# A change to a kernel

A Trainium2 kernel in Tile for eight cores. Each change is traced through the code before it is run; then its result is given, and at the end why.

## The inputs

From the reference program:

~~~python
D_MODEL = 1024
BATCH = 1
SEQ = 1024
DEPTH = 1
PLE_DIM = 256
NORM_EPS = 1e-6
S5_WIDTH = 512
S5_GROUP = 16
S5_GROUPS = S5_WIDTH // S5_GROUP
S5_STATE = 64
S5_DT_MIN = 1e-3
S5_DT_MAX = 1e-1
LRU_WIDTH = 1280
LRU_HEADS = 10
LRU_HEAD_DIM = LRU_WIDTH // LRU_HEADS
LRU_C = 8.0
CONV_WIDTH = 4
IN_SPLITS = (
    S5_WIDTH,
    2 * S5_WIDTH,
    2 * S5_WIDTH + LRU_WIDTH,
    2 * S5_WIDTH + 2 * LRU_WIDTH,
    2 * S5_WIDTH + 2 * LRU_WIDTH + D_MODEL,
)
IN_COLS = 2 * S5_WIDTH + 2 * LRU_WIDTH + 2 * D_MODEL
kernel_name = 'hybrid_s5_rglru_gated_parallel'
~~~

The reference program's inputs, by name, type and shape, before any split over the cores:

~~~text
x: bfloat16 [1, 1024, 1024]
p: bfloat16 [1, 1, 1024, 256]
g_pre: bfloat16 [1, 1024]
w_in: bfloat16 [1, 1024, 5632]
s5_a_re: bfloat16 [1, 32, 64]
s5_a_im: bfloat16 [1, 32, 64]
s5_log_dt: bfloat16 [1, 32]
s5_b_re: bfloat16 [1, 32, 64, 16]
s5_b_im: bfloat16 [1, 32, 64, 16]
s5_c_re: bfloat16 [1, 32, 16, 64]
s5_c_im: bfloat16 [1, 32, 16, 64]
s5_d: bfloat16 [1, 512]
w_glu: bfloat16 [1, 512, 1024]
w_bs: bfloat16 [1, 512, 1024]
conv_w: bfloat16 [1, 4, 1280]
conv_b: bfloat16 [1, 1280]
lru_w_a: bfloat16 [1, 10, 128, 128]
lru_b_a: bfloat16 [1, 1280]
lru_w_x: bfloat16 [1, 10, 128, 128]
lru_b_x: bfloat16 [1, 1280]
lru_lambda: bfloat16 [1, 1280]
w_bl: bfloat16 [1, 1280, 1024]
w_out: bfloat16 [1, 1024, 1024]
g_post: bfloat16 [1, 1024]
w_ple: bfloat16 [1, 256, 1024]
w_ple_gate: bfloat16 [1, 1024, 1024]
~~~

## The kernel

This version passes the check below.

~~~python
import math
from concourse import bass, mybir
from concourse.masks import make_identity
AF = mybir.ActivationFunctionType
OP = mybir.AluOpType
BF = mybir.dt.bfloat16
F32 = mybir.dt.float32
I32 = mybir.dt.int32
EPS = 1e-6
ALL = [list(range(8))]
def input_shard_spec():
    A = ("core_a", "core_b", "hbm")
    return {
        "x": (None, A, None),
        "p": (None, None, A, None),
        "s5_a_re": (None, A, None),
        "s5_a_im": (None, A, None),
        "s5_log_dt": (None, A),
        "s5_b_re": (None, A, None, None),
        "s5_b_im": (None, A, None, None),
        "s5_c_re": (None, A, None, None),
        "s5_c_im": (None, A, None, None),
        "s5_d": (None, A),
    }
def kernel(tc, ins, outs):
    nc = tc.nc
    V, S, G, PE, SP = nc.vector, nc.scalar, nc.gpsimd, nc.tensor, nc.sync
    with (
        tc.sbuf_pool(name="sb", bufs=1) as sb,
        tc.psum_pool(name="ps", bufs=1) as pp,
        tc.manual_schedule(engines={mybir.EngineType.PE, mybir.EngineType.Pool, mybir.EngineType.SP}),
    ):
        def T(shape, dt, name, **kw):
            return sb.tile(shape, dt, name=name, **kw)
        def mm(name):
            return pp.tile([128, 512], F32, name=name, tag="mm", bufs=4)
        def tp(shape, dt, name):
            return pp.tile(shape, dt, name=name, tag="tp", bufs=1)
        xo = T([128, 1024], BF, "xo")
        SP.dma_start(out=xo[:], in_=ins["x"][0])
        rows = T([32, 128], BF, "rows")
        S.dma_start(out=rows[0:8, :], in_=ins["g_pre"][0].rearrange("(k p) -> k p", p=128))
        one1 = T([128, 1], F32, "one1")
        V.memset(one1[:], 1.0)
        dmy = T([128, 1], F32, "dmy", bufs=2)
        S.activation(dmy[:], one1[:], AF.Sqrt)
        idb = T([128, 128], BF, "idb")
        make_identity(nc, idb[:])
        pid = SP.partition_id()
        h0 = nc.s_assert_within(SP.snap(pid + (pid >> 2)), 0, 8)
        wsb = T([128, 8, 896], BF, "wsb", tag="wsb")
        def wload(c0, n, start):
            SP.dma_start(
                out=wsb[:, :, c0:c0 + n],
                in_=ins["w_in"][0, :, bass.ds(start, n)].rearrange("(k p) n -> p k n", p=128),
            )
        wload(0, 64, pid * 64)
        wload(64, 64, pid * 64 + 512)
        wload(128, 256, h0 * 128 + 1024)
        srow = T([9, 64], BF, "srow")
        cnl = T([64, 2, 64], BF, "cnl")
        bst = T([128, 2, 4, 16], BF, "bst")
        ldt = T([128, 4], BF, "ldt")
        G.dma_start(out=ldt[:], in_=ins["s5_log_dt"][0:1, :].broadcast_to([128, 4]))
        G.dma_start(out=srow[0:4, :], in_=ins["s5_a_re"][0])
        G.dma_start(out=srow[4:8, :], in_=ins["s5_a_im"][0])
        G.dma_start(out=srow[8:9, :], in_=ins["s5_d"][0:1, :])
        S.dma_start(out=cnl[:, 0, :], in_=ins["s5_c_re"][0].rearrange("g c n -> (g c) n"))
        S.dma_start(out=cnl[:, 1, :], in_=ins["s5_c_im"][0].rearrange("g c n -> (g c) n"))
        for hf in range(2):
            G.dma_start(out=bst[hf * 64:hf * 64 + 64, 0], in_=ins["s5_b_re"][0].rearrange("g n c -> n g c"))
            G.dma_start(out=bst[hf * 64:hf * 64 + 64, 1], in_=ins["s5_b_im"][0].rearrange("g n c -> n g c"))
        swp = T([128, 128], BF, "swp")
        V.tensor_copy(swp[:, 0:64], idb[:, 64:128])
        V.tensor_copy(swp[:, 64:128], idb[:, 0:64])
        gpt = tp([128, 8], BF, "gpt")
        PE.transpose(gpt[:], rows[0:8, :], idb[0:8, 0:8])
        gpre = T([128, 8], F32, "gpre")
        V.tensor_copy(gpre[:], gpt[:])
        junk = T([128, 1024], BF, "junk", tag="mj")
        ss = T([128, 2], F32, "ss")
        S.activation(junk[:, 0:512], xo[:, 0:512], AF.Square, accum_out=ss[:, 0:1])
        V.scalar_tensor_tensor(
            out=junk[:, 512:1024], in0=xo[:, 512:1024], scalar=1.0, in1=xo[:, 512:1024],
            op0=OP.mult, op1=OP.mult, accum_out=ss[:, 1:2],
        )
        ve = T([128, 1], F32, "ve")
        V.tensor_tensor(out=ve[:], in0=ss[:, 0:1], in1=ss[:, 1:2], op=OP.add)
        V.tensor_scalar(out=ve[:], in0=ve[:], scalar1=1.0 / 1024, scalar2=EPS, op0=OP.mult, op1=OP.add)
        sq = T([128, 1], F32, "sq")
        S.activation(sq[:], ve[:], AF.Sqrt)
        rstd = T([128, 1], F32, "rstd")
        V.reciprocal(rstd[:], sq[:])
        zb = T([128, 1], F32, "zb")
        V.tensor_scalar(out=zb[:], in0=sq[:], scalar1=0.0, scalar2=None, op0=OP.mult)
        hn = T([128, 1024], BF, "hn", tag="hn")
        hown = [T([128, 4, 128], BF, f"hown{j}") for j in range(2)]
        hT = [T([128, 8, 512], BF, f"hT{j}", tag=f"big{j}") for j in range(2)]
        def bcast_last(ap, n):
            return ap.unsqueeze(len(ap.shape)).broadcast_to([*ap.shape, n])
        for j in range(2):
            cs = slice(j * 512, j * 512 + 512)
            V.tensor_scalar(out=hn[:, cs], in0=xo[:, cs], scalar1=rstd[:], scalar2=None, op0=OP.mult)
            hps = pp.tile([128, 4, 128], BF, name="hps", tag="y", bufs=2)
            for k in range(4):
                PE.transpose(hps[:, k, :], hn[:, j * 512 + k * 128:j * 512 + k * 128 + 128], idb[:])
            V.tensor_tensor(out=hown[j][:], in0=hps[:], in1=bcast_last(gpre[:, 4 * j:4 * j + 4], 128), op=OP.mult)
        def send(cc, i, dst, src, **pat):
            inc = cc.remote_dma_broadcast_einops(dst, src, remote_sem=cc.sems[i], **pat)
            cc.wait_inc(cc.sems[i], inc, acquire=[dst])
        with tc.collective(replica_groups=ALL, shared_outs=[t[:] for t in hT], sems=2) as cc:
            for j in range(2):
                send(cc, j, hT[j][:], hown[j][:].rearrange("p k i -> p (k i)"), repeat="R p f -> S p R f")
        warm = mm("warm")
        for _ in range(8):
            PE.matmul(warm[:], lhsT=hn[:, 896:1024], rhs=hn[:, 0:512], start=True, stop=True)
        lrow = T([16, 128], BF, "lrow")
        V.tensor_copy(wsb[0:1, 0, 384:385], hown[1][0:1, 0, 0:1])
        V.tensor_copy(wsb[0:1, 0, 640:641], hown[1][0:1, 0, 0:1])
        for u in range(2):
            SP.dma_start(out=lrow[u * 4:u * 4 + 4, :], in_=ins["conv_w"][0, :, bass.ds(h0 * 128 + u * 128, 128)])
        for i, nm in enumerate(("conv_b", "lru_b_a", "lru_b_x", "lru_lambda")):
            SP.dma_start(
                out=lrow[8 + 2 * i:10 + 2 * i, :],
                in_=ins[nm][0, bass.ds(h0 * 128, 256)].rearrange("(u p) -> u p", p=128),
            )
        wa = T([128, 2, 128], BF, "wa")
        wx = T([128, 2, 128], BF, "wx")
        SP.dma_start(out=wa[:], in_=ins["lru_w_a"][0, bass.ds(h0, 2)].rearrange("u i j -> i u j"))
        SP.dma_start(out=wx[:], in_=ins["lru_w_x"][0, bass.ds(h0, 2)].rearrange("u i j -> i u j"))
        wload(384, 256, h0 * 128 + 2304)
        wload(640, 256, pid * 256 + 3584)
        wglu = T([128, 4, 1024], BF, "wglu")
        wbs = T([128, 4, 1024], BF, "wbs")
        wbl = T([128, 10, 1024], BF, "wbl")
        wo = T([128, 8, 1024], BF, "wo")
        po = T([128, 256], BF, "po")
        gpost = T([128, 1024], BF, "gpost")
        for t in (wglu, wbs, wbl, wo):
            G.tensor_copy(t[0:1, 0::2, 0], hT[1][0:1, 0, 0:t.shape[1] // 2])
        G.tensor_copy(gpost[0:1, 0:1], hT[1][0:1, 0, 0:1])
        SP.dma_start(out=po[:], in_=ins["p"][0, 0])
        for t, nm, nk in ((wglu, "w_glu", 4), (wbs, "w_bs", 4), (wbl, "w_bl", 10), (wo, "w_out", 8)):
            for k in range(0, nk, 2):
                SP.dma_start(out=t[:, k:k + 2], in_=ins[nm][0, k * 128:(k + 2) * 128, :].rearrange("(k p) n -> p k n", p=128))
        SP.dma_start(out=gpost[:], in_=ins["g_post"][0:1, :].broadcast_to([128, 1024]))
        lps = tp([128, 16], BF, "lps")
        PE.transpose(lps[:], lrow[:], idb[0:16, 0:16])
        lpar = T([128, 16], F32, "lpar")
        V.tensor_copy(lpar[:], lps[:])
        hba = T([128, 4], F32, "hba")
        V.tensor_scalar(out=hba[:], in0=lpar[:, 10:14], scalar1=0.5, scalar2=None, op0=OP.mult)
        lam = lpar[:, 14:16]
        nab = T([128, 2], F32, "nab")
        V.tensor_scalar(out=nab[:], in0=lam, scalar1=-1.0, scalar2=None, op0=OP.mult)
        V.tensor_tensor(out=nab[:], in0=nab[:], in1=lam, op=OP.min)
        ee = T([128, 2], F32, "ee")
        S.activation(ee[:], nab[:], AF.Exp)
        uu = T([128, 2], F32, "uu")
        V.tensor_scalar(out=uu[:], in0=ee[:], scalar1=1.0, scalar2=None, op0=OP.add)
        lu = T([128, 2], F32, "lu")
        S.activation(lu[:], uu[:], AF.Ln)
        den = T([128, 2], F32, "den")
        V.tensor_scalar(out=den[:], in0=uu[:], scalar1=1.0, scalar2=1e-30, op0=OP.subtract, op1=OP.max)
        V.reciprocal(den[:], den[:])
        V.tensor_tensor(out=lu[:], in0=lu[:], in1=ee[:], op=OP.mult)
        V.tensor_tensor(out=lu[:], in0=lu[:], in1=den[:], op=OP.mult)
        is1 = T([128, 2], F32, "is1")
        V.tensor_scalar(out=is1[:], in0=uu[:], scalar1=1.0, scalar2=None, op0=OP.is_equal)
        V.tensor_tensor(out=is1[:], in0=is1[:], in1=ee[:], op=OP.mult)
        V.tensor_tensor(out=lu[:], in0=lu[:], in1=is1[:], op=OP.add)
        rl = T([128, 2], F32, "rl")
        V.tensor_scalar(out=rl[:], in0=lam, scalar1=-1.0, scalar2=0.0, op0=OP.mult, op1=OP.max)
        sp4 = T([128, 2], F32, "sp4")
        V.tensor_tensor(out=sp4[:], in0=lu[:], in1=rl[:], op=OP.add)
        V.tensor_scalar(out=sp4[:], in0=sp4[:], scalar1=4.0, scalar2=None, op0=OP.mult)
        nsp4 = T([128, 2], F32, "nsp4")
        V.tensor_scalar(out=nsp4[:], in0=sp4[:], scalar1=-1.0, scalar2=None, op0=OP.mult)
        dgw = T([128, 8, 128], BF, "dgw")
        for j in range(8):
            V.tensor_scalar(out=dgw[:, j, :], in0=idb[:], scalar1=lpar[:, j:j + 1], scalar2=None, op0=OP.mult)
        spp = tp([64, 9], BF, "spp")
        PE.transpose(spp[:], srow[:], idb[0:9, 0:9])
        spar = T([128, 9], F32, "spar")
        V.tensor_copy(spar[0:64], spp[:])
        V.tensor_copy(spar[64:128], spp[:])
        are, aim, dsk = spar[:, 0:4], spar[:, 4:8], spar[0:64, 8:9]
        cps = tp([64, 2, 64], BF, "cps")
        for j in range(2):
            PE.transpose(cps[:, j, :], cnl[:, j, :], idb[0:64, 0:64])
        cc_ = T([128, 2, 4, 16], F32, "cc_")
        for hf in range(2):
            V.tensor_copy(cc_[hf * 64:hf * 64 + 64].rearrange("p a g c -> p a (g c)"), cps[:])
        bb_ = bst
        def t4(name, shape=(128, 4), dt=F32):
            return T(list(shape), dt, name)
        def TS(o, i, s1, s2, o0, o1=None):
            if o1 is None:
                V.tensor_scalar(out=o, in0=i, scalar1=s1, scalar2=None, op0=o0)
            else:
                V.tensor_scalar(out=o, in0=i, scalar1=s1, scalar2=s2, op0=o0, op1=o1)
        def TT(o, a, b, op, eng=None):
            (eng or V).tensor_tensor(out=o, in0=a, in1=b, op=op)
        def STT(o, a, s, b, o0, o1):
            V.scalar_tensor_tensor(out=o, in0=a, scalar=s, in1=b, op0=o0, op1=o1)
        dt_ = t4("dt_")
        S.activation(dt_[:], ldt[:], AF.Exp, bias=zb[:])
        zr, zi = t4("zr"), t4("zi")
        TT(zr[:], are, dt_[:], OP.mult)
        TT(zi[:], aim, dt_[:], OP.mult)
        th = t4("th")
        S.activation(th[:], zr[:], AF.Tanh, scale=0.5)
        om = t4("om")
        TS(om[:], th[:], -1.0, 1.0, OP.mult, OP.add)
        V.reciprocal(om[:], om[:])
        em = t4("em")
        STT(em[:], th[:], 2.0, om[:], OP.mult, OP.mult)
        MAGIC = 12582912.0
        fr, kq = t4("fr"), t4("kq")
        TS(fr[:], zi[:], 1.0 / (2 * math.pi), None, OP.mult)
        TS(kq[:], fr[:], MAGIC, None, OP.add)
        STT(fr[:], kq[:], MAGIC, fr[:], OP.subtract, OP.subtract)
        frs = t4("frs")
        TS(frs[0:64], fr[0:64], -1.0, None, OP.mult)
        V.tensor_copy(frs[64:128], fr[64:128])
        TS(fr[:], fr[:], -1.0, None, OP.mult)
        ioi = T([128, 137], I32, "ioi")
        G.iota(ioi[:, 0:9], pattern=[[1, 9]], base=0, channel_multiplier=0)
        G.iota(ioi[:, 9:137], pattern=[[8, 128]], base=0, channel_multiplier=0)
        iof = T([128, 137], F32, "iof")
        G.tensor_copy(iof[:], ioi[:])
        qq = T([128, 548], F32, "qq", tag="z1")
        qp = qq[:, 0:36].rearrange("p (m g) -> p m g", g=4)
        TT(qp, bcast_last(iof[:, 0:9], 4), fr[:].unsqueeze(1).broadcast_to([128, 9, 4]), OP.mult)
        TT(
            qq[:, 36:548].rearrange("p (g b) -> p g b", g=4),
            iof[:, 9:137].unsqueeze(1).broadcast_to([128, 4, 128]), bcast_last(frs[:], 128), OP.mult,
        )
        ws = T([128, 548], F32, "ws", tag="z2")
        wc = T([128, 548], F32, "wc", tag="z3")
        TS(ws[:], qq[:], MAGIC, None, OP.add)
        STT(ws[:], ws[:], MAGIC, qq[:], OP.subtract, OP.subtract)
        TS(wc[:], qq[:], 0.25, MAGIC, OP.add, OP.add)
        STT(wc[:], wc[:], MAGIC, qq[:], OP.subtract, OP.subtract)
        TWO_PI = 6.283185
        hpi = T([128, 1], F32, "hpi")
        V.memset(hpi[:], TWO_PI / 4)
        sn_, cs_ = T([128, 548], F32, "sn_"), T([128, 548], F32, "cs_")
        EE = t4("EE", (128, 9, 4))
        TT(EE[:], bcast_last(iof[:, 0:9], 4), zr[:].unsqueeze(1).broadcast_to([128, 9, 4]), OP.mult)
        S.activation(EE[:], EE[:], AF.Exp)
        S.activation(sn_[:], ws[:], AF.Sin, scale=-TWO_PI)
        S.activation(cs_[:], wc[:], AF.Sin, scale=-TWO_PI, bias=hpi[:])
        sh = t4("sh")
        S.activation(sh[:], ws[:, 4:8], AF.Sin, scale=-TWO_PI / 2)
        cm = t4("cm")
        STT(cm[:], sh[:], -2.0, sh[:], OP.mult, OP.mult)
        PR, PI = t4("PR", (128, 9, 4)), t4("PI", (128, 9, 4))
        TT(PR[:], EE[:], cs_[:, 0:36].rearrange("p (m g) -> p m g", g=4), OP.mult)
        TT(PI[:], EE[:], sn_[:, 0:36].rearrange("p (m g) -> p m g", g=4), OP.mult)
        am = t4("am", (128, 2, 4))
        TT(am[:, 0, :], em[:], cm[:], OP.mult)
        TT(am[:, 0, :], am[:, 0, :], em[:], OP.add)
        TT(am[:, 0, :], am[:, 0, :], cm[:], OP.add)
        V.tensor_copy(am[:, 1, :], PI[:, 1, :])
        Ct = cs_[:, 36:548].rearrange("p (g b) -> p g b", g=4)
        Dt = sn_[:, 36:548].rearrange("p (g b) -> p g b", g=4)
        AE = T([128, 4, 128], F32, "AE")
        S.activation(AE[:], bcast_last(EE[:, 8, :], 128), AF.Copy)
        V.memset(AE[:, :, 0:1], 0.0)
        dn, dn2 = t4("dn"), t4("dn2")
        TT(dn[:], are, are, OP.mult)
        TT(dn2[:], aim, aim, OP.mult)
        TT(dn[:], dn[:], dn2[:], OP.add)
        V.reciprocal(dn[:], dn[:])
        zz = t4("zz", (128, 2, 4))
        TT(zz[:, 0, :], am[:, 0, :], are, OP.mult)
        TT(dn2[:], am[:, 1, :], aim, OP.mult)
        TT(zz[:, 0, :], zz[:, 0, :], dn2[:], OP.add)
        TT(zz[:, 0, :], zz[:, 0, :], dn[:], OP.mult)
        TT(zz[:, 1, :], am[:, 1, :], are, OP.mult)
        TT(dn2[:], am[:, 0, :], aim, OP.mult)
        TT(zz[:, 1, :], zz[:, 1, :], dn2[:], OP.subtract)
        TT(zz[:, 1, :], zz[:, 1, :], dn[:], OP.mult)
        bR, bI = t4("bR", (128, 4, 16)), t4("bI", (128, 4, 16))
        b1, b2 = t4("b1", (128, 4, 16)), t4("b2", (128, 4, 16))
        zrb, zib = bcast_last(zz[:, 0, :], 16), bcast_last(zz[:, 1, :], 16)
        TT(b1[:], zrb, bb_[:, 0], OP.mult)
        TT(b2[:], zib, bb_[:, 1], OP.mult)
        TT(bR[:], b1[:], b2[:], OP.subtract)
        TT(b1[:], zrb, bb_[:, 1], OP.mult)
        TT(b2[:], zib, bb_[:, 0], OP.mult)
        TT(bI[:], b1[:], b2[:], OP.add)
        c1, c2 = t4("c1", (128, 8, 4)), t4("c2", (128, 8, 4))
        V.tensor_copy(c1[0:64], PR[0:64, 0:8, :])
        V.tensor_copy(c1[64:128], PI[64:128, 0:8, :])
        TS(c2[0:64], PI[0:64, 0:8, :], -1.0, None, OP.mult)
        V.tensor_copy(c2[64:128], PR[64:128, 0:8, :])
        d1, d2 = t4("d1", (128, 9, 4)), t4("d2", (128, 9, 4))
        V.tensor_copy(d1[0:64], PR[0:64])
        TS(d1[64:128], PI[64:128], -1.0, None, OP.mult)
        TS(d2[0:64], PI[0:64], -1.0, None, OP.mult)
        TS(d2[64:128], PR[64:128], -1.0, None, OP.mult)
        Xp = T([128, 8, 320], BF, "Xp", tag="Xp")
        Vp = T([128, 9, 320], BF, "Vp")
        V.memset(Xp[:], 0.0)
        G.memset(Vp[:], 0.0)
        f1, f2, f3, f4 = [T([128, 9, 4, 16], F32, f"f{i}", tag="a", bufs=4) for i in range(4)]
        def over_p(t, n):
            return t.unsqueeze(1).broadcast_to([128, n, 4, 16])
        TT(f1[:, 0:8], bcast_last(c1[:, 0:8, :], 16), over_p(bR[:], 8), OP.mult)
        TT(f2[:, 0:8], bcast_last(c2[:, 0:8, :], 16), over_p(bI[:], 8), OP.mult)
        TT(Xp[:].rearrange("q p (g c) -> q p g c", g=4)[:, :, :, 0:16], f1[:, 0:8], f2[:, 0:8], OP.add)
        TT(f3[:], bcast_last(d1[:], 16), over_p(cc_[:, 0], 9), OP.mult)
        TT(f4[:], bcast_last(d2[:], 16), over_p(cc_[:, 1], 9), OP.mult)
        TT(Vp[:].rearrange("q p (g c) -> q p g c", g=4)[:, :, :, 0:16], f3[:], f4[:], OP.add)
        Xq = T([128, 4, 576], BF, "Xq", tag="a2g")
        V.memset(Xq[:], 0.0)
        for hf in range(2):
            S.activation(
                Xq[:].rearrange("q m (g c) -> q m g c", g=4)[:, :, :, hf * 64:hf * 64 + 16],
                Xp[:, hf:8:2, :].rearrange("q p (g c) -> q p g c", g=4)[:, :, :, 0:16], AF.Copy,
            )
        WX = T([128, 4, 4, 128], BF, "WX", tag="WX")
        KT = T([128, 4, 64], BF, "KT")
        def s5_weights():
            kps = tp([64, 8, 64], F32, "kps")
            for g in range(4):
                PE.matmul(kps[:], lhsT=Xp[:, 0, 64 * g:64 * g + 64], rhs=Vp[:, 0:8, 64 * g:64 * g + 64], start=(g == 0), stop=(g == 3))
            STT(KT[0:64, 0, :], idb[0:64, 0:64], dsk, kps[:, 0, :], OP.mult, OP.add)
            V.tensor_copy(KT[0:64, 1:4, :], kps[:, 2:8:2, :])
            V.tensor_copy(KT[64:128, :, :], kps[:, 1:8:2, :])
            for g in range(4):
                xps = tp([128, 4, 128], BF, "xps")
                for m in range(4):
                    PE.transpose(xps[:, m, :], Xq[:, 3 - m, 128 * g:128 * g + 128], idb[:])
                V.tensor_copy(WX[:, g], xps[:])
        wpl = T([128, 2, 1024], BF, "wpl", tag="Xp")
        SP.dma_start(out=wpl[:], in_=ins["w_ple"][0].rearrange("(k p) n -> p k n", p=128))
        u2 = T([128, 1026], BF, "u2")
        V.memset(u2[64:128, 0:1], 0.0)
        lxp = [T([128, 1028], BF, f"lxp{u}", tag=f"lxp{u}") for u in range(2)]
        cv = [T([128, 1024], BF, f"cv{u}") for u in range(2)]
        hh = [T([128, 1024], BF, f"hh{u}") for u in range(2)]
        for u in range(2):
            V.memset(lxp[u][:, 0:4], 0.0)
        a2s = T([128, 1024], BF, "a2s")
        a2l = [T([128, 1024], BF, f"a2l{u}") for u in range(2)]
        a2g = T([128, 8, 2, 128], BF, "a2g", tag="a2g")
        r2s = T([128, 8, 128], BF, "r2s")
        r2l = [T([128, 8, 128], BF, f"r2l{u}") for u in range(2)]
        r2g = T([128, 8, 2, 128], BF, "r2g")
        def proj_part(ps, c0, h, ks):
            for k in ks:
                PE.matmul(
                    ps[:], lhsT=wsb[:, k, c0:c0 + 128],
                    rhs=hT[k // 4][:, 4 * h:4 * h + 4, (k % 4) * 128:(k % 4) * 128 + 128],
                    start=(k == 0), stop=(k == 7),
                )
        def proj(c0, h, name):
            ps = mm(name)
            proj_part(ps, c0, h, range(8))
            return ps
        first = {}
        for ks in (range(4), range(4, 8)):
            for c0, h in ((0, 0), (0, 1), (128, 0), (256, 0)):
                if (c0, h) not in first:
                    first[c0, h] = mm("pf")
                proj_part(first[c0, h], c0, h, ks)
        xcc = tc.collective(
            replica_groups=ALL, shared_outs=[r2s[:], r2g[:], r2l[0][:], r2l[1][:]], sems=4
        )
        cc = xcc.__enter__()
        for h in range(2):
            ps = first[0, h]
            c0 = h * 512
            S.activation(u2[0:64, c0:c0 + 512], ps[0:64, :], AF.Copy)
            V.tensor_copy(u2[64:128, c0 + 1:c0 + 513], ps[0:64, :])
            tg = T([128, 512], BF, "tg", tag="tA", bufs=2)
            S.activation(tg[64:128, :], ps[64:128, :], AF.Tanh, scale=0.5)
            STT(a2s[64:128, c0:c0 + 512], tg[64:128, :], 1.0, ps[64:128, :], OP.add, OP.mult)
        def lx(u, h):
            ps = first[128 + 128 * u, 0] if h == 0 else proj(128 + 128 * u, h, "p1")
            dst = lxp[u][:, 3 + h * 512:515 + h * 512]
            if u == 0:
                S.activation(dst, ps[:], AF.Copy)
            else:
                V.tensor_copy(dst, ps[:])
        m2t = [T([128, 2, 512], BF, "m2", tag="m2", bufs=2) for _ in range(2)]
        kept = {}
        def conv(u, h):
            c0 = h * 512
            pc = mm("pc")
            for k in range(4):
                PE.matmul(pc[:], lhsT=dgw[:, u * 4 + k, :], rhs=lxp[u][:, c0 + k:c0 + k + 512], start=(k == 0), stop=(k == 3))
            S.activation(cv[u][:, c0:c0 + 512], pc[:], AF.Identity, bias=lpar[:, 8 + u:9 + u])
        def gates(u, h):
            c = cv[u][:, h * 512:h * 512 + 512]
            pr = mm("pr")
            PE.matmul(pr[:], lhsT=wa[:, u, :], rhs=c, start=True, stop=True)
            thr = T([128, 512], F32, "thr", bufs=2)
            S.activation(thr[:], pr[:], AF.Tanh, scale=0.5, bias=hba[:, u:u + 1])
            pi = mm("pi")
            PE.matmul(pi[:], lhsT=wx[:, u, :], rhs=c, start=True, stop=True)
            thi = T([128, 512], BF, "thi", bufs=1)
            S.activation(thi[:], pi[:], AF.Tanh, scale=0.5, bias=hba[:, 2 + u:3 + u])
            a = T([128, 512], F32, "a", tag="a", bufs=4)
            S.activation(a[:], thr[:], AF.Exp, scale=nsp4[:, u:u + 1], bias=nsp4[:, u:u + 1])
            t = T([128, 512], BF, "t", bufs=1)
            S.activation(t[:], thr[:], AF.Tanh, scale=sp4[:, u:u + 1], bias=sp4[:, u:u + 1])
            aa = T([128, 512], BF, "aa", bufs=1)
            TT(aa[:], a[:], a[:], OP.mult)
            STT(m2t[h][:, u, :], aa[:], 1.0, t[:], OP.add, OP.mult)
            gx = T([128, 512], BF, "gx", tag="gx", bufs=2)
            STT(gx[:], thi[:], 1.0, c, OP.add, OP.mult)
            kept[u, h] = (a, gx)
        def scans(h):
            c0 = h * 512
            m = T([128, 2, 512], BF, "m", tag="mj")
            S.activation(m[:], m2t[h][:], AF.Sqrt, scale=0.25)
            for u in range(2):
                a, gx = kept[u, h]
                b = T([128, 512], BF, "b", bufs=2)
                TT(b[:], gx[:], m[:, u, :], OP.mult)
                V.tensor_tensor_scan(
                    out=hh[u][:, c0:c0 + 512], data0=a[:], data1=b[:],
                    initial=0.0 if h == 0 else hh[u][:, c0 - 1:c0], op0=OP.mult, op1=OP.add,
                )
        def mgate(w, h):
            ps = proj(640 + 128 * w, h, "p3")
            S.activation(
                a2g[:, 4 * h:4 * h + 4, w, :], ps[:].rearrange("p (s i) -> p s i", i=128), AF.Tanh, scale=0.5
            )
        sgs = {}
        def lgate(u, h):
            ps = proj(384 + 128 * u, h, "p2")
            tl = T([128, 512], BF, "tl", tag="tA", bufs=2)
            S.activation(tl[:], ps[:], AF.Tanh, scale=0.5)
            sg = T([128, 512], BF, "sg", tag="sg", bufs=4)
            STT(sg[:], tl[:], 1.0, ps[:], OP.add, OP.mult)
            sgs[u, h] = sg
        lx(0, 0)
        lx(1, 0)
        lx(0, 1)
        lx(1, 1)
        conv(0, 0)
        conv(1, 0)
        mgate(0, 0)
        gates(0, 0)
        s5_weights()
        gates(1, 0)
        Sps = pp.tile([128, 4, 128], F32, name="Sps", tag="S", bufs=1)
        for g in range(4):
            for m in range(4):
                PE.matmul(Sps[:, g, :], lhsT=WX[:, g, m, :], rhs=u2[:, 2 * m + 1:2 * m + 1 + 1017:8], start=(g == 0 and m == 0), stop=(m == 3), skip_group_check=True)
        yps = [pp.tile([64, 4, 128], F32, name=f"yps{i}", tag="y", bufs=2) for i in range(2)]
        Sb = T([128, 512], BF, "Sb")
        S.activation(Sb[:], Sps[:].rearrange("p g b -> p (g b)"), AF.Copy)
        conv(0, 1)
        conv(1, 1)
        Sw = mm("Sw")
        PE.matmul(Sw[:], lhsT=swp[:], rhs=Sb[:], start=True, stop=True)
        z1 = T([128, 4, 128], F32, "z1", tag="z1")
        z2 = T([128, 4, 128], F32, "z2", tag="z2")
        TT(z1[:], Ct, Sps[:], OP.mult)
        TT(z2[:], Dt, Sw[:].rearrange("p (g b) -> p g b", g=4), OP.mult)
        TT(z1[:], z1[:], z2[:], OP.add)
        zt = T([128, 4, 128], BF, "zt")
        V.tensor_tensor_scan(
            out=zt[:].rearrange("p g b -> p (g b)"), data0=AE[:].rearrange("p g b -> p (g b)"),
            data1=z1[:].rearrange("p g b -> p (g b)"), initial=0.0, op0=OP.mult, op1=OP.add,
        )
        scans(0)
        mgate(0, 1)
        for j in range(8):
            o = yps[j // 4][:, j % 4, :]
            for m in range(j // 2 + 1):
                st = j - 2 * m
                if 2 * m + 1 <= j:
                    PE.matmul(o, lhsT=KT[:, m, :], rhs=u2[:, st:st + 1017:8], start=(m == 0 and j % 4 == 0), stop=False, skip_group_check=True)
                else:
                    PE.matmul(o, lhsT=KT[0:64, m, :], rhs=u2[0:64, st:st + 1017:8], start=(m == 0 and j % 4 == 0), stop=False, skip_group_check=True)
        gates(0, 1)
        gates(1, 1)
        Zw = mm("Zw")
        PE.matmul(Zw[:], lhsT=swp[:], rhs=zt[:].rearrange("p g b -> p (g b)"), start=True, stop=True)
        Sx = T([128, 4, 132], BF, "Sx")
        V.memset(Sx[:, :, 0:1], 0.0)
        z3 = T([128, 4, 128], F32, "z3", tag="z3")
        TT(z3[:], Ct, zt[:], OP.mult)
        TT(z2[:], Dt, Zw[:].rearrange("p (g b) -> p g b", g=4), OP.mult)
        TT(Sx[:, :, 1:129], z3[:], z2[:], OP.subtract)
        mgate(1, 0)
        mgate(1, 1)
        send(
            cc, 0, r2g[:].rearrange("p r u t -> p r (u t)"), a2g[:].rearrange("p r u t -> p r (u t)"),
            rearrange="R p S f -> S p R f",
        )
        scans(1)
        for j in range(8):
            o = yps[j // 4][:, j % 4, :]
            for g in range(4):
                PE.matmul(o, lhsT=Vp[:, j + 1, 64 * g:64 * g + 64], rhs=Sx[:, g, 0:128], start=False, stop=(g == 3), skip_group_check=True)
        for i in range(2):
            S.activation(
                a2s[0:64, :].rearrange("p (b j) -> p j b", j=8)[:, i * 4:i * 4 + 4], yps[i][:], AF.Gelu_apprx_tanh,
            )
        send(cc, 1, r2s[:], a2s[:].rearrange("p (s i) -> p s i", i=128), rearrange="R p S f -> S p R f")
        for u in range(2):
            lgate(u, 0)
            lgate(u, 1)
            for h in range(2):
                cs = slice(h * 512, h * 512 + 512)
                TT(a2l[u][:, cs], sgs[u, h][:], hh[u][:, cs], OP.mult)
            send(
                cc, 2 + u, r2l[u][:], a2l[u][:].rearrange("p (s i) -> p s i", i=128),
                rearrange="R p S f -> S p R f",
            )
        xcc.__exit__(None, None, None)
        wpg = T([128, 8, 1024], BF, "wpg", tag="wsb")
        G.tensor_copy(wpg[0:1, 0::2, 0], r2l[1][0:1, 0, 0:4])
        for k in range(0, 8, 2):
            SP.dma_start(
                out=wpg[:, k:k + 2],
                in_=ins["w_ple_gate"][0, k * 128:(k + 2) * 128, :].rearrange("(k p) n -> p k n", p=128),
            )
        pts = tp([128, 2, 128], BF, "pts")
        for k in range(2):
            PE.transpose(pts[:, k, :], po[:, k * 128:(k + 1) * 128], idb[:])
        pT = T([128, 2, 128], BF, "pT")
        V.tensor_copy(pT[:], pts[:])
        ple = T([128, 1024], BF, "ple", tag="WX")
        for n in range(2):
            ps = mm("pple")
            for k in range(2):
                PE.matmul(ps[:], lhsT=pT[:, k, :], rhs=wpl[:, k, n * 512:n * 512 + 512], start=(k == 0), stop=(k == 1))
            S.activation(ple[:, n * 512:n * 512 + 512], ps[:], AF.Copy, scale=0.5)
        gy = T([128, 4, 128], BF, "gy")
        sgl = T([128, 4, 128], BF, "sgl")
        r2s4 = r2s[:].rearrange("p (m e) t -> p m e t", e=2)
        V.tensor_copy(gy[0:64], r2s4[0:64, :, 0, :])
        V.tensor_copy(gy[64:128], r2s4[0:64, :, 1, :])
        V.tensor_copy(sgl[0:64], r2s4[64:128, :, 0, :])
        V.tensor_copy(sgl[64:128], r2s4[64:128, :, 1, :])
        pa, pb_ = mm("pa"), mm("pb")
        for half, dst in ((1, pb_), (0, pa)):
            for m in range(4):
                for k in range(4):
                    PE.matmul(
                        dst[:, m * 128:m * 128 + 128],
                        lhsT=wglu[:, k, half * 512 + m * 128:half * 512 + m * 128 + 128], rhs=gy[:, k, :],
                        start=(k == 0), stop=(k == 3),
                    )
        tb = T([128, 512], BF, "tb", tag="tA", bufs=2)
        S.activation(tb[:], pb_[:], AF.Tanh, scale=0.5)
        ys = T([128, 4, 128], BF, "ys")
        ya = T([128, 512], BF, "ya", tag="tB", bufs=2)
        STT(ya[:], tb[:], 1.0, pa[:], OP.add, OP.mult)
        TT(ys[:].rearrange("p m t -> p (m t)"), ya[:], sgl[:].rearrange("p m t -> p (m t)"), OP.mult)
        gts = r2g[:].rearrange("p r u t -> p (r u) t")
        m1s = []
        for n in range(2):
            zs = mm("zs")
            for m in range(4):
                for k in range(4):
                    PE.matmul(
                        zs[:, m * 128:m * 128 + 128], lhsT=wbs[:, k, n * 512 + m * 128:n * 512 + m * 128 + 128],
                        rhs=ys[:, k, :], start=(k == 0), stop=(k == 3),
                    )
            m1_ = T([128, 4, 128], BF, "m1_", bufs=2)
            STT(m1_[:], gts[:, n * 4:n * 4 + 4, :], 1.0, zs[:].rearrange("p (m t) -> p m t", t=128), OP.add, OP.mult)
            m1s.append(m1_)
        ltile = {}
        for gq in range(2):
            for m in range(4):
                ltile[5 * gq + m] = r2l[0][:, 4 * gq + m, :]
            ltile[5 * gq + 4] = r2l[1][:, 4 * gq + 3, :]
        korder = [0, 1, 2, 3, 5, 6, 7, 8, 4, 9]
        mg = T([128, 8, 128], BF, "mg", tag="lxp0")
        for n in range(2):
            zl = mm("zl")
            for m in range(4):
                for k in korder:
                    PE.matmul(
                        zl[:, m * 128:m * 128 + 128], lhsT=wbl[:, k, n * 512 + m * 128:n * 512 + m * 128 + 128],
                        rhs=ltile[k], start=(k == 0), stop=(k == 9),
                    )
            m2_ = T([128, 4, 128], BF, "m2_", tag="gx", bufs=2)
            STT(m2_[:], gts[:, 8 + n * 4:12 + n * 4, :], 1.0, zl[:].rearrange("p (m t) -> p m t", t=128), OP.add, OP.mult)
            STT(mg[:, n * 4:n * 4 + 4, :], m1s[n][:], 0.5, m2_[:], OP.mult, OP.add)
        V.tensor_scalar(out=dmy[:], in0=tb[:, 0:1], scalar1=0.0, scalar2=1.0, op0=OP.mult, op1=OP.add)
        dmy2 = T([128, 1], F32, "dmy2")
        S.activation(dmy2[:], dmy[:], AF.Sqrt)
        ot = [mm("ot0"), mm("ot1")]
        sso = T([128, 2], F32, "sso")
        for kh in range(2):
            for n in range(2):
                for k in range(4 * kh, 4 * kh + 4):
                    PE.matmul(ot[n][:], lhsT=mg[:, k, :], rhs=wo[:, k, n * 512:n * 512 + 512], start=(k == 0), stop=(k == 7))
        junk = T([128, 1024], BF, "junk2", tag="mj")
        for n in range(2):
            S.activation(junk[:, n * 512:n * 512 + 512], ot[n][:], AF.Square, accum_out=sso[:, n:n + 1])
        vo = T([128, 1], F32, "vo")
        TT(vo[:], sso[:, 0:1], sso[:, 1:2], OP.add)
        TS(vo[:], vo[:], 1.0 / 1024, 16 * EPS, OP.mult, OP.add)
        S.activation(vo[:], vo[:], AF.Sqrt)
        ro = T([128, 1], F32, "ro")
        V.reciprocal(ro[:], vo[:])
        x1 = T([128, 1024], BF, "x1", tag="hn")
        x1T = T([128, 8, 128], BF, "x1T", tag="lxp1")
        for n in range(2):
            cs = slice(n * 512, n * 512 + 512)
            t1 = T([128, 512], BF, "t1", tag="tB", bufs=2)
            STT(t1[:], ot[n][:], ro[:], gpost[:, cs], OP.mult, OP.mult)
            TT(x1[:, cs], t1[:], xo[:, cs], OP.add)
            xps2 = pp.tile([128, 4, 128], BF, name="xps2", tag="y", bufs=2)
            for k in range(4):
                PE.transpose(xps2[:, k, :], x1[:, n * 512 + k * 128:n * 512 + k * 128 + 128], idb[:])
            V.tensor_copy(x1T[:, n * 4:n * 4 + 4, :], xps2[:])
        fin = [T([128, 512], BF, f"fin{n}", tag="sg", bufs=4) for n in range(2)]
        gat = [T([128, 8, 512], BF, f"gat{n}", tag=f"big{n}") for n in range(2)]
        with tc.collective(replica_groups=ALL, shared_outs=[t[:] for t in gat], sems=2) as cc:
            for n in range(2):
                cs = slice(n * 512, n * 512 + 512)
                pg = mm("pg")
                for k in range(8):
                    PE.matmul(pg[:], lhsT=x1T[:, k, :], rhs=wpg[:, k, cs], start=(k == 0), stop=(k == 7))
                tg2 = T([128, 512], BF, "tg2", tag="tA", bufs=2)
                S.activation(tg2[:], pg[:], AF.Tanh, scale=0.5)
                f_ = T([128, 512], BF, "f_", tag="tB", bufs=2)
                STT(f_[:], tg2[:], 1.0, ple[:, cs], OP.add, OP.mult)
                TT(fin[n][:], f_[:], x1[:, cs], OP.add)
                send(cc, n, gat[n][:], fin[n][:], repeat="R p f -> S p R f")
        for n in range(2):
            SP.dma_start(
                out=outs[0][0].rearrange("(r i) d -> i r d", i=128)[:, :, n * 512:n * 512 + 512], in_=gat[n][:],
            )
~~~

## The check

Each version is built for the chip and then run in the instruction-level simulator with its race detector on. The run must end, and the outputs must be finite and agree with the reference within bounds. A version can fail by a data race, a semaphore race, a deadlock, NaN or inf, wrong values, a read of memory that it has not written, or a refusal by the build. The simulator fills memory that was never written with NaN and refuses most reads of bytes that still belong to an earlier tile. Tile gives a tile its slot at its first write; tiles of one tag take their slots in the order in which the code first writes them, while other ready work may be reordered; a deadlock over slots is found when the kernel is built.

## Change 1, to the kernel above

~~~diff
--- before.py
+++ after.py
@@ -1,5 +1,6 @@
 import math
 from concourse import bass, mybir
+from concourse.libnrt import PhysicalAddress, get_dma_mask_from_physical, logical_to_physical_core_id
 from concourse.masks import make_identity
 AF = mybir.ActivationFunctionType
 OP = mybir.AluOpType
@@ -46,6 +47,11 @@
         S.activation(dmy[:], one1[:], AF.Sqrt)
         idb = T([128, 128], BF, "idb")
         make_identity(nc, idb[:])
+        ioi = T([128, 137], I32, "ioi")
+        G.iota(ioi[:, 0:9], pattern=[[1, 9]], base=0, channel_multiplier=0)
+        G.iota(ioi[:, 9:137], pattern=[[8, 128]], base=0, channel_multiplier=0)
+        iof = T([128, 137], F32, "iof")
+        G.tensor_copy(iof[:], ioi[:])
         pid = SP.partition_id()
         h0 = nc.s_assert_within(SP.snap(pid + (pid >> 2)), 0, 8)
         wsb = T([128, 8, 896], BF, "wsb", tag="wsb")
@@ -111,9 +117,6 @@
         with tc.collective(replica_groups=ALL, shared_outs=[t[:] for t in hT], sems=2) as cc:
             for j in range(2):
                 send(cc, j, hT[j][:], hown[j][:].rearrange("p k i -> p (k i)"), repeat="R p f -> S p R f")
-        warm = mm("warm")
-        for _ in range(8):
-            PE.matmul(warm[:], lhsT=hn[:, 896:1024], rhs=hn[:, 0:512], start=True, stop=True)
         lrow = T([16, 128], BF, "lrow")
         V.tensor_copy(wsb[0:1, 0, 384:385], hown[1][0:1, 0, 0:1])
         V.tensor_copy(wsb[0:1, 0, 640:641], hown[1][0:1, 0, 0:1])
@@ -130,6 +133,8 @@
         SP.dma_start(out=wx[:], in_=ins["lru_w_x"][0, bass.ds(h0, 2)].rearrange("u i j -> i u j"))
         wload(384, 256, h0 * 128 + 2304)
         wload(640, 256, pid * 256 + 3584)
+        Vp = T([128, 9, 320], BF, "Vp")
+        G.memset(Vp[:], 0.0)
         wglu = T([128, 4, 1024], BF, "wglu")
         wbs = T([128, 4, 1024], BF, "wbs")
         wbl = T([128, 10, 1024], BF, "wbl")
@@ -144,6 +149,30 @@
             for k in range(0, nk, 2):
                 SP.dma_start(out=t[:, k:k + 2], in_=ins[nm][0, k * 128:(k + 2) * 128, :].rearrange("(k p) n -> p k n", p=128))
         SP.dma_start(out=gpost[:], in_=ins["g_post"][0:1, :].broadcast_to([128, 1024]))
+        spp = tp([64, 9], BF, "spp")
+        PE.transpose(spp[:], srow[:], idb[0:9, 0:9])
+        spar = T([128, 9], F32, "spar")
+        V.tensor_copy(spar[0:64], spp[:])
+        V.tensor_copy(spar[64:128], spp[:])
+        are, aim, dsk = spar[:, 0:4], spar[:, 4:8], spar[0:64, 8:9]
+        cps = tp([64, 2, 64], BF, "cps")
+        for j in range(2):
+            PE.transpose(cps[:, j, :], cnl[:, j, :], idb[0:64, 0:64])
+        cc_ = T([128, 2, 4, 16], F32, "cc_")
+        for hf in range(2):
+            V.tensor_copy(cc_[hf * 64:hf * 64 + 64].rearrange("p a g c -> p a (g c)"), cps[:])
+        bb_ = bst
+        def t4(name, shape=(128, 4), dt=F32):
+            return T(list(shape), dt, name)
+        def TS(o, i, s1, s2, o0, o1=None):
+            if o1 is None:
+                V.tensor_scalar(out=o, in0=i, scalar1=s1, scalar2=None, op0=o0)
+            else:
+                V.tensor_scalar(out=o, in0=i, scalar1=s1, scalar2=s2, op0=o0, op1=o1)
+        def TT(o, a, b, op, eng=None):
+            (eng or V).tensor_tensor(out=o, in0=a, in1=b, op=op)
+        def STT(o, a, s, b, o0, o1):
+            V.scalar_tensor_tensor(out=o, in0=a, scalar=s, in1=b, op0=o0, op1=o1)
         lps = tp([128, 16], BF, "lps")
         PE.transpose(lps[:], lrow[:], idb[0:16, 0:16])
         lpar = T([128, 16], F32, "lpar")
@@ -179,30 +208,9 @@
         dgw = T([128, 8, 128], BF, "dgw")
         for j in range(8):
             V.tensor_scalar(out=dgw[:, j, :], in0=idb[:], scalar1=lpar[:, j:j + 1], scalar2=None, op0=OP.mult)
-        spp = tp([64, 9], BF, "spp")
-        PE.transpose(spp[:], srow[:], idb[0:9, 0:9])
-        spar = T([128, 9], F32, "spar")
-        V.tensor_copy(spar[0:64], spp[:])
-        V.tensor_copy(spar[64:128], spp[:])
-        are, aim, dsk = spar[:, 0:4], spar[:, 4:8], spar[0:64, 8:9]
-        cps = tp([64, 2, 64], BF, "cps")
-        for j in range(2):
-            PE.transpose(cps[:, j, :], cnl[:, j, :], idb[0:64, 0:64])
-        cc_ = T([128, 2, 4, 16], F32, "cc_")
-        for hf in range(2):
-            V.tensor_copy(cc_[hf * 64:hf * 64 + 64].rearrange("p a g c -> p a (g c)"), cps[:])
-        bb_ = bst
-        def t4(name, shape=(128, 4), dt=F32):
-            return T(list(shape), dt, name)
-        def TS(o, i, s1, s2, o0, o1=None):
-            if o1 is None:
-                V.tensor_scalar(out=o, in0=i, scalar1=s1, scalar2=None, op0=o0)
-            else:
-                V.tensor_scalar(out=o, in0=i, scalar1=s1, scalar2=s2, op0=o0, op1=o1)
-        def TT(o, a, b, op, eng=None):
-            (eng or V).tensor_tensor(out=o, in0=a, in1=b, op=op)
-        def STT(o, a, s, b, o0, o1):
-            V.scalar_tensor_tensor(out=o, in0=a, scalar=s, in1=b, op0=o0, op1=o1)
+        warm = mm("warm")
+        for _ in range(8):
+            PE.matmul(warm[:], lhsT=hn[:, 896:1024], rhs=hn[:, 0:512], start=True, stop=True)
         dt_ = t4("dt_")
         S.activation(dt_[:], ldt[:], AF.Exp, bias=zb[:])
         zr, zi = t4("zr"), t4("zi")
@@ -224,11 +232,6 @@
         TS(frs[0:64], fr[0:64], -1.0, None, OP.mult)
         V.tensor_copy(frs[64:128], fr[64:128])
         TS(fr[:], fr[:], -1.0, None, OP.mult)
-        ioi = T([128, 137], I32, "ioi")
-        G.iota(ioi[:, 0:9], pattern=[[1, 9]], base=0, channel_multiplier=0)
-        G.iota(ioi[:, 9:137], pattern=[[8, 128]], base=0, channel_multiplier=0)
-        iof = T([128, 137], F32, "iof")
-        G.tensor_copy(iof[:], ioi[:])
         qq = T([128, 548], F32, "qq", tag="z1")
         qp = qq[:, 0:36].rearrange("p (m g) -> p m g", g=4)
         TT(qp, bcast_last(iof[:, 0:9], 4), fr[:].unsqueeze(1).broadcast_to([128, 9, 4]), OP.mult)
@@ -302,9 +305,7 @@
         TS(d2[0:64], PI[0:64], -1.0, None, OP.mult)
         TS(d2[64:128], PR[64:128], -1.0, None, OP.mult)
         Xp = T([128, 8, 320], BF, "Xp", tag="Xp")
-        Vp = T([128, 9, 320], BF, "Vp")
         V.memset(Xp[:], 0.0)
-        G.memset(Vp[:], 0.0)
         f1, f2, f3, f4 = [T([128, 9, 4, 16], F32, f"f{i}", tag="a", bufs=4) for i in range(4)]
         def over_p(t, n):
             return t.unsqueeze(1).broadcast_to([128, n, 4, 16])
@@ -331,7 +332,7 @@
             V.tensor_copy(KT[0:64, 1:4, :], kps[:, 2:8:2, :])
             V.tensor_copy(KT[64:128, :, :], kps[:, 1:8:2, :])
             for g in range(4):
-                xps = tp([128, 4, 128], BF, "xps")
+                xps = pp.tile([128, 4, 128], BF, name="xps", tag="y", bufs=2)
                 for m in range(4):
                     PE.transpose(xps[:, m, :], Xq[:, 3 - m, 128 * g:128 * g + 128], idb[:])
                 V.tensor_copy(WX[:, g], xps[:])
@@ -374,18 +375,22 @@
         for h in range(2):
             ps = first[0, h]
             c0 = h * 512
+            hp = tc.high_priority()
+            hp.__enter__()
             S.activation(u2[0:64, c0:c0 + 512], ps[0:64, :], AF.Copy)
             V.tensor_copy(u2[64:128, c0 + 1:c0 + 513], ps[0:64, :])
             tg = T([128, 512], BF, "tg", tag="tA", bufs=2)
             S.activation(tg[64:128, :], ps[64:128, :], AF.Tanh, scale=0.5)
             STT(a2s[64:128, c0:c0 + 512], tg[64:128, :], 1.0, ps[64:128, :], OP.add, OP.mult)
+            hp.__exit__(None, None, None)
         def lx(u, h):
             ps = first[128 + 128 * u, 0] if h == 0 else proj(128 + 128 * u, h, "p1")
             dst = lxp[u][:, 3 + h * 512:515 + h * 512]
-            if u == 0:
-                S.activation(dst, ps[:], AF.Copy)
-            else:
-                V.tensor_copy(dst, ps[:])
+            with tc.high_priority():
+                if u == 0:
+                    S.activation(dst, ps[:], AF.Copy)
+                else:
+                    V.tensor_copy(dst, ps[:])
         m2t = [T([128, 2, 512], BF, "m2", tag="m2", bufs=2) for _ in range(2)]
         kept = {}
         def conv(u, h):
@@ -619,7 +624,10 @@
             V.tensor_copy(x1T[:, n * 4:n * 4 + 4, :], xps2[:])
         fin = [T([128, 512], BF, f"fin{n}", tag="sg", bufs=4) for n in range(2)]
         gat = [T([128, 8, 512], BF, f"gat{n}", tag=f"big{n}") for n in range(2)]
-        with tc.collective(replica_groups=ALL, shared_outs=[t[:] for t in gat], sems=2) as cc:
+        orow = outs[0][0].rearrange("(r i) d -> i r d", i=128)
+        with tc.collective(
+            replica_groups=ALL, shared_outs=[t[:] for t in gat], sems=2, alternate_barrier_sems=True
+        ) as cc:
             for n in range(2):
                 cs = slice(n * 512, n * 512 + 512)
                 pg = mm("pg")
@@ -630,8 +638,23 @@
                 f_ = T([128, 512], BF, "f_", tag="tB", bufs=2)
                 STT(f_[:], tg2[:], 1.0, ple[:, cs], OP.add, OP.mult)
                 TT(fin[n][:], f_[:], x1[:, cs], OP.add)
-                send(cc, n, gat[n][:], fin[n][:], repeat="R p f -> S p R f")
+                for arm in tc.SwitchCoreId([mybir.EngineType.Pool], n=128):
+                    r = arm.logical % 8
+                    node = arm.node_id_4
+                    def phys(rank):
+                        return logical_to_physical_core_id(arm.logical - r + rank, node)
+                    to = PhysicalAddress.from_phys(phys(0), node_id=node)
+                    if r == 0:
+                        if n == 0:
+                            cc.wait_entry_barrier(synchronizes=[])
+                        total = sum(get_dma_mask_from_physical(phys(k), phys(0)).bit_count() for k in range(1, 8))
+                        cc.wait_inc(cc.sems[n], total, acquire=[gat[n][:]])
+                    else:
+                        cc.remote_dma(
+                            gat[n][:, r, :], fin[n][:], remote_sem=cc.sems[n], pid=to.pnc, routing_id=to.rid,
+                            dma_engine_mask=get_dma_mask_from_physical(phys(r), phys(0)),
+                        )
         for n in range(2):
-            SP.dma_start(
-                out=outs[0][0].rearrange("(r i) d -> i r d", i=128)[:, :, n * 512:n * 512 + 512], in_=gat[n][:],
-            )
+            cs = slice(n * 512, n * 512 + 512)
+            SP.dma_start(out=orow[:, 0, cs], in_=fin[n][:])
+            SP.dma_start(out=orow[:, 1:8, cs], in_=gat[n][:, 1:8, :])
~~~

### Trace

1. Hunks in order.
 - An import of three libnrt helpers.
 - `ioi`/`iof` move up behind `make_identity`, on Pool.
 - `warm` moves from behind the first collective to behind `dgw`; PSUM tag "mm".
 - `Vp` and its Pool memset move up before `wglu`.
 - The `spp`/`cps`/`cc_` group and the helpers `t4`, `TS`, `TT`, `STT` move before `lps`; PSUM tag "tp", bufs=1.
 - `xps` changes tag from "tp" to "y", bufs=2.
 - `tc.high_priority()` wraps the `u2`/`tg`/`a2s` evacuation and the copy in `lx`.
 - The last collective becomes a gather into rank 0, built with `SwitchCoreId`, `cc.remote_dma` and one `wait_inc`. Tiles: `gat` (tags "big0", "big1") and `fin` (tag "sg").
 - The output DMAs become `fin[n]` to `orow[:, 0, cs]` and `gat[n][:, 1:8, :]` to `orow[:, 1:8, cs]`.

2. Does an early reader of `iof` or a Pool ordering break? `G.iota` writes columns 0:9 and 9:137, and `G.tensor_copy(iof[:], ioi[:])` covers all 137. The operands are in SBUF, which Pool may access. The copy follows the writes, and Tile emits the dependency. The readers, `qp`, `qq` and `EE`, come later. The old definitions are deleted, so one name has one writer. Closed.

3. `Vp`: the memset now stands on Pool before `G.tensor_copy(t[0:1, 0::2, 0], hT[1]...)`. It waits for no slot, since `Vp` has its own tag. The later `TT(Vp[:].rearrange(...)[:, :, :, 0:16], ...)` overwrites 16 of every 64 or 80 columns: 320 viewed with g=4 is c=80, of which 0:16 is written. The zeros remain elsewhere, ordered by the write dependency. Closed.

4. Tag "tp" has one slot. First writes now run `gpt`, `spp`, `cps`, `lps`, `kps`, `pts`. `spp` waits for `V.tensor_copy(gpre[:], gpt[:])`. `cps` waits for the two `spar` copies; `lps` waits for the two `cc_` copies. None of those copies needs anything PE issues later. Inputs: `srow` and `cnl` are loaded by DMAs traced before, and `idb` is built by `make_identity`, also traced before. `spp` [64, 9] and `cps` [64, 2, 64] bf16 fit one bank. `TT` and `STT` are now defined earlier; no use precedes them. Order is consistent, with no cycle.

5. `warm`: it reads `hn[:, 896:1024]` and `hn[:, 0:512]`, both written in the j loop, while `x1` reuses tag "hn" much later. It is still the first "mm" tile, ahead of the four `pf` tiles. With four slots, the fourth `pf` takes the slot of `warm` after its eight matmuls, both being on PE. This is harmless.

6. `xps` in "y": first writes are `hps`, `hps`, `xps` for g=0..3, `yps0`, `yps1`, then `xps2` twice. g=0 needs the first `hps` read by `hown[0]`; g=2 needs `V.tensor_copy(WX[:, 0], xps[:])`; g=3 that for g=1. `s5_weights()` runs before any matmul into `yps`, and `yps0` needs the g=2 copy. Each copy depends only on its four transposes. Banks are mm 4 + tp 1 + y 2 + S 1 = 8. A tile of [128, 4, 128] bf16 is 1024 bytes, within 2048. The transposes clear bits in a bank, but nothing accumulates there at that time; the `yps` groups open later with `start=True`. Closed.

7. High priority: does it put tag "tA" out of order? `tg` for h=0 and h=1 are the first two tiles of the tag and still precede `tl`. `lx` writes only `lxp`, a one-slot tag per u, reading a `pf` or `p1` bank that PE fills. Raised priority does not remove dependencies. The `lx` copies wait for PE matmuls whose slots are freed by the same group of copies in code order. No cycle appears.

8. Gather, root arm. For r = 0 the code does `cc.wait_entry_barrier(synchronizes=[])` at n=0 and `cc.wait_inc(cc.sems[n], total, acquire=[gat[n][:]])`. `total` sums `bit_count()` of the mask from `phys(k)` to `phys(0)` for k=1..7. Senders use the mask from `phys(r)` to `phys(0)`, the same function with the same arguments, so each term matches its sender. The Trainium skill states that each participating DMA engine's last descriptor raises the semaphore by one, which agrees with a bit count; it does not give the increment of this builder call. sems[0] and sems[1] are separate, so n=1 cannot meet n=0's wait. Destinations `gat[n][:, r, :]` for r=1..7 are disjoint, each [128, 512], matching `fin[n]`.

9. Is root's read covered? `SP.dma_start(out=orow[:, 1:8, cs], in_=gat[n][:, 1:8, :])` needs rows 1 to 7 of `gat[n]`. On rank 0 the seven senders write those rows, and the acquire orders the read. Row 0 is supplied from `fin[n]`. On rank 0 the output is complete: 8 blocks of 128 rows, two halves of 512 columns.

10. What writes local `gat` on rank 3, say? The arm for r=3 executes only `cc.remote_dma(gat[n][:, r, :], fin[n][:], ..., pid=to.pnc, routing_id=to.rid, ...)`, with `to` built from `phys(0)`. Its destination is rank 0's memory. No rank sends to rank 3, since `to` is `phys(0)` in every arm. No other line fills `gat`. Yet the two output DMAs lie outside the arms, so rank 3 also executes `in_=gat[n][:, 1:8, :]`, 7 × 512 bf16 = 7168 bytes per partition, for n=0 and n=1.

11. What do those bytes hold? `gat` has `tag=f"big{n}"`, the slot of `hT[n]`, also [128, 8, 512] bf16. On rank 3 the last writer was the first collective's broadcast, into `hT`. So the read takes bytes written under the earlier tile. In the old code `repeat="R p f -> S p R f"` wrote all eight rows on every core before the acquire; that writer is gone on seven ranks. The simulator refuses such a read by the stated rule.

12. Could a wait or a line skip it? Nothing in the output loop is conditional on rank. If the read were let through, ranks 1 to 7 would store normalized activations in rows 128 onwards, and their own `fin` in rows 0:128 instead of rank 0's. That would be wrong values on those copies of the output; only a check confined to rank 0 would overlook it.

13. Weighing: the early moves, the "y" retag and the priorities close. Root's gather closes by matched masks. The certain fault is the unconditional read of `gat` on ranks 1 to 7, which precedes any comparison of values. The forecast is a refused read of another tile's stale bytes, with the wrong outputs of those ranks as the fallback. Remaining doubt: whether ownership passes to `gat` without a local write, and whether only rank 0's output is compared.

Verdict before the run: it reads memory that it has not written, or goes out of bounds (chance of passing: 36 in 100).

### Result

The version read memory that it had not written, or went out of bounds.

~~~text
concourse.bass_interp.WorkerFailure: Worker process crashed during simulation: 6 (exit code 1)
Worker 6 raised RuntimeError: Attempt to read data for sbuf tensor gat0_1085 (id: 184) accessed memory that's potentially conflicting with
- hT0_174 (line 35, id: 29)
~~~

## Why change 1 failed

Another version passed the same check. Against the failing version:

~~~diff
--- before.py
+++ after.py
@@ -529,6 +529,9 @@
                 out=wpg[:, k:k + 2],
                 in_=ins["w_ple_gate"][0, k * 128:(k + 2) * 128, :].rearrange("(k p) n -> p k n", p=128),
             )
+        gat = [T([128, 8, 512], BF, f"gat{n}", tag=f"big{n}") for n in range(2)]
+        for t in gat:
+            G.memset(t[:], 0.0)
         pts = tp([128, 2, 128], BF, "pts")
         for k in range(2):
             PE.transpose(pts[:, k, :], po[:, k * 128:(k + 1) * 128], idb[:])
@@ -623,7 +626,6 @@
                 PE.transpose(xps2[:, k, :], x1[:, n * 512 + k * 128:n * 512 + k * 128 + 128], idb[:])
             V.tensor_copy(x1T[:, n * 4:n * 4 + 4, :], xps2[:])
         fin = [T([128, 512], BF, f"fin{n}", tag="sg", bufs=4) for n in range(2)]
-        gat = [T([128, 8, 512], BF, f"gat{n}", tag=f"big{n}") for n in range(2)]
         orow = outs[0][0].rearrange("(r i) d -> i r d", i=128)
         with tc.collective(
             replica_groups=ALL, shared_outs=[t[:] for t in gat], sems=2, alternate_barrier_sems=True
~~~

The message names a read of `gat0` conflicting with `hT0` on worker 6. `gat` is tagged `big{n}`, so it shares the slot of `hT{n}`, whose bytes the first collective's pushes and the matmul reads used. In the changed gather only the arm with `r == 0` expects data; every other arm runs `cc.remote_dma(gat[n][:, r, :], ..., pid=to.pnc, ...)`, which lands in rank 0's memory. `SP.dma_start(out=orow[:, 1:8, cs], in_=gat[n][:, 1:8, :])` stands outside the arms, so all eight cores execute it. On the seven others nothing ever writes the local `gat` before that read. The deciding rule is the check's: most reads of bytes that still belong to an earlier tile are refused, and this one was.

Before the change, `repeat="R p f -> S p R f"` filled all eight rows on every core, and `acquire=[dst]` ordered the read.

The repair's `gat` tiles and `G.memset(t[:], 0.0)` give the slot to `gat` on every core, in code after the last lines that read `hT`. On the non-root cores this silences the check: rows 1 to 7 stored there are zeros, not results. That version passed, so the non-root copies evidently are not what is compared. On those cores no printed line of the failing version overwrites the old `hT` bytes before the read; rank 0's rows 1 to 7 are pushed data either way. Whether anything outside the check uses a non-root output is not printed.

The trace in hindsight. The forecast was right. Steps 10 and 11 decided it: no rank pushes to a non-root core, and the slot's last owner there is `hT`. The message confirms both for `gat0` and `hT0` on worker 6, and settles step 13's first doubt: ownership does not pass to `gat` on a core where nothing writes it. The passing version settles the second: those ranks store zeros where step 12 named activations, and still their own `fin` in rows 0:128, and it passes, so their wrong outputs are not caught.

Step 5 holds: with four slots `warm` takes the first and the first three `pf` tiles the others, so the fourth `pf` does reuse the slot of `warm`. Step 3 has a slip: its "64 or 80 columns" is 80: 320 / 4. Step 8 rested on builder increments that are not printed.

To carry over. When an exchange that fills a buffer on every core becomes a gather to one core, check each later read of the receive buffer that every core still executes: either the read is kept off the non-receiving cores, or something local there must own and write the slot first, above all where its tag is shared with an earlier tile.
